# A change to a kernel

A Trainium2 kernel in Tile. Each change is traced through the code before it is run; then its result is given, and at the end why.

## The inputs

From the reference program:

~~~python
D_MODEL = 1024
BATCH = 1
SEQ = 256
DEPTH = 2
CTX_LEN = 256
GRID_W = 64
HEAD_DIM = 64
N_Q_HEADS = 4
N_KV_HEADS = 2
Q_PER_KV = N_Q_HEADS // N_KV_HEADS
Q_W = N_Q_HEADS * HEAD_DIM
KV_W = N_KV_HEADS * HEAD_DIM
FOURIER_GROUPS = 4
FOURIER_GROUP_W = 64
F_W = FOURIER_GROUPS * FOURIER_GROUP_W
N_BRANCH = 4
BRANCH_W = 256
IN_W = 3 * (Q_W + 2 * KV_W) + F_W + N_BRANCH * D_MODEL
Q_BLOCK = 128
WINDOW = 128
NA_KH_MAX = 8
NA_KW = 16
ROPE_THETA = 10000.0
N_EXPERTS = 16
EXPERT_FF = 1024
EC_CAPACITY = 2
N_MOD = 6
DN_ALPHA = (2 * DEPTH) ** 0.25
DN_BETA = (8 * DEPTH) ** -0.25
LN_EPS = 1e-6
RMS_EPS = 1e-6
NEG_INF = -1e30
kernel_name = "hybrid_gated_mixers_ec_moe_dit"
_drawn_inputs = setup_inputs
def setup_inputs(seed: int = 0) -> dict:
    key = jax.random.key(seed)
    ks = jax.random.split(key, 22)
    L, D, E, F = DEPTH, D_MODEL, N_EXPERTS, EXPERT_FF
    def nrm(k, shape, s):
        return jax.random.normal(k, shape, jnp.float32) * s
    return {
        "x": nrm(ks[0], (BATCH, SEQ, D), 1.0),
        "c": nrm(ks[1], (BATCH, D), 1.0),
        "ctx": nrm(ks[2], (BATCH, CTX_LEN, D), 1.0),
        "c_ctx": nrm(ks[3], (D,), 1.0),
        "w_mod": nrm(ks[4], (L, D, N_MOD * D), 0.5 * D ** -0.5),
        "b_mod": nrm(ks[5], (L, N_MOD * D), 0.02),
        "w_in": nrm(ks[6], (L, D, IN_W), D ** -0.5),
        "qk_gain": 1.0 + nrm(ks[7], (L, 2, HEAD_DIM), 0.1),
        "sink_logit": nrm(ks[8], (L, N_Q_HEADS), 0.5),
        "na_rpb": nrm(ks[9], (L, N_Q_HEADS, 2 * NA_KH_MAX - 1, 2 * NA_KW - 1), 0.5),
        "w_branch": nrm(ks[10], (L, N_BRANCH, BRANCH_W, D), DN_BETA * BRANCH_W ** -0.5),
        "w_out": nrm(ks[11], (L, D, D), DN_BETA * D ** -0.5),
        "ln1_g": 1.0 + nrm(ks[12], (L, D), 0.1),
        "ln1_b": nrm(ks[13], (L, D), 0.02),
        "w_router": nrm(ks[14], (L, D, E), D ** -0.5),
        "w_gate": nrm(ks[15], (L, E, D, F), D ** -0.5),
        "w_up": nrm(ks[16], (L, E, D, F), D ** -0.5),
        "w_down": nrm(ks[17], (L, E, F, D), DN_BETA * F ** -0.5),
        "ln2_g": 1.0 + nrm(ks[18], (L, D), 0.1),
        "ln2_b": nrm(ks[19], (L, D), 0.02),
    }
def setup_inputs(seed=0):
    import zlib
    import numpy as np
    out = dict(_drawn_inputs(seed))
    spreads = {}
    factors = {'ctx': 8.0,
     'c_ctx': 4.642,
     'b_mod': 8.0,
     'qk_gain': 8.0,
     'sink_logit': 171.72,
     'na_rpb': 8.0}
    for name, (base, spread) in spreads.items():
        noise = np.random.default_rng([zlib.crc32(name.encode()), seed]).standard_normal(out[name].shape)
        drawn = base * np.exp(spread * noise) if base else spread * noise
        out[name] = __import__('jax').numpy.asarray(drawn.astype(out[name].dtype))
    for name, factor in factors.items():
        out[name] = (out[name] * factor).astype(out[name].dtype)
    return out
~~~

## The kernel

This version passes the check below. Parts that the changes do not touch are left out, as marked.

~~~python
import math
from collections import deque
from contextlib import ExitStack, contextmanager
import concourse.bass as bass
import concourse.tile as tile
from concourse import mybir
from concourse._compat import with_exitstack
F32 = mybir.dt.float32
F32R = mybir.dt.float32r
AF = mybir.ActivationFunctionType
OP = mybir.AluOpType
AX = mybir.AxisListType.X
PSUM = bass.MemoryType.PSUM
D = 1024
S = 256
L = 2
NE = 16
CAP = 32
FF = 1024
NA = 2 * 8 - 1
NB = 2 * 16 - 1
ALPHA = (2 * L) ** 0.25
EPS = 1e-6
GATE0 = 1792
MIX = {"a": (0, 512), "f": (512, 256), "c": (768, 512), "d": (1280, 512)}
BR = {"a": 0, "f": 1, "c": 2, "d": 3}
CONST_COLS = {}
_o = 0
for _n, _w in (("cs", 1024), ("cc", 128), ("sc", 128), ("cos", 128), ("sin", 128),
               ("win", 256), ("nam", 64), ("tri", 128), ("flip", 128), ("iota", 32)):
    CONST_COLS[_n] = (_o, _o + _w)
    _o += _w
N_CONST = _o
def constants():
# ... lines 35 to 46 left out
    for g in range(2):
        s = slice(g * 64, g * 64 + 64)
        cc[s, s] = np.cos(a64) * norm
        sc[s, s] = -np.sin(a64) * norm
# ... lines 51 to 67 left out
    blocks["flip"] = (p[:, None] // 64 * 64 + 63 - p[:, None] % 64 == p[None, :]).astype(f4)
    blocks["iota"] = np.broadcast_to(np.arange(1, 33), (128, 32))
    out = np.empty((128, N_CONST), f4)
    for n, (a, b) in CONST_COLS.items():
        out[:, a:b] = blocks[n]
    sel = (p[:, None] % 32 == np.arange(16)[None, :]).astype(f4)
    return out, np.concatenate([np.eye(128, dtype=f4), sel], 1)
@with_exitstack
def trunk(ctx: ExitStack, tc: tile.TileContext, x, c, ctx_in, c_ctx, w_mod, b_mod, w_in, qk_gain,
          sink_logit, na_rpb, w_branch, w_out, ln1_g, ln1_b, w_router, w_gate, w_up, w_down,
          ln2_g, ln2_b, consts, ident_in, out):
    nc = tc.nc
    V, A, G, T = nc.vector, nc.scalar, nc.gpsimd, nc.tensor
    ctx.enter_context(tc.manual_schedule(engines={mybir.EngineType.SP, mybir.EngineType.Pool}))
    one = ctx.enter_context(tc.tile_pool(name="one", bufs=1))
    pool = ctx.enter_context(tc.tile_pool(name="pool", bufs=1))
    psum = ctx.enter_context(tc.tile_pool(name="psum", bufs=1, space=PSUM))
    N_RAW, N_W8, N_T2 = 4, 8, 7
    N4 = {"b4": 10, "p": 2, "pt": 2}
    def raw_t(shape):
        return pool.tile(shape, F32, name="raw", tag="raw", bufs=N_RAW)
    def w8(shape, dt=F32):
        return pool.tile(shape, dt, name="w8", tag="w8", bufs=N_W8)
    def b4(shape, tag="b4", dt=F32):
        return pool.tile(shape, dt, name=tag, tag=tag, bufs=N4[tag])
    def big(shape, tag, dt=F32):
        return pool.tile(shape, dt, name=tag, tag=tag, bufs=1)
    def t2(shape, dt=F32):
        return pool.tile(shape, dt, name="t2", tag="t2", bufs=N_T2)
    def st(shape, dt=F32):
        return pool.tile(shape, dt, name="st", tag="st", bufs=12)
    def ps_mm(shape=(128, 512)):
        return psum.tile(list(shape), F32, name="mm", tag="mm", bufs=4)
    def ps_t(shape=(128, 512)):
        return psum.tile(list(shape), F32, name="pt", tag="pt", bufs=2)
    def ps_s():
        return psum.tile([128, 2, 512], F32, name="ps", tag="ps", bufs=1)
    def bcast_row(ap, n):
        return bass.AP(tensor=ap.tensor, offset=ap.offset, ap=[[0, 128], [1, n]])
    idsel = one.tile([128, 144], F32, name="idsel")
    A.dma_start(idsel, ident_in)
    ident, sel = idsel[:, 0:128], idsel[:, 128:144]
    csrc = one.tile([16, 128], F32, name="csrc")
    nc.sync.dma_start(csrc[0:8], c.rearrange("o (k p) -> (o k) p", p=128))
    nc.sync.dma_start(csrc[8:16], c_ctx.rearrange("(k p) -> k p", p=128))
    cst = one.tile([128, N_CONST], F32, name="cst")
    def const(n):
        a, b = CONST_COLS[n]
        return cst[:, a:b]
    cs_t = const("cs").rearrange("p (t n) -> p t n", t=2)
    cos_t = const("cos").rearrange("p (t n) -> p t n", t=2)
    sin_t = const("sin").rearrange("p (t n) -> p t n", t=2)
    win_t = const("win").rearrange("p (t n) -> p t n", t=2)
    ones = one.tile([128, 128], F32, name="ones")
    V.memset(ones, 1.0)
    neg_half = one.tile([128, 8], F32, name="nhalf")
    V.memset(neg_half, -0.5)
    c_st = one.tile([128, 8, 38], F32, name="c_st")
    V.memset(c_st, 0.0)
    bT, modT, lnT = [], [], []
    for l in range(L):
        bT.append(one.tile([128, 48], F32, name=f"bT{l}"))
        modT.append(one.tile([128, 12, 4, 2], F32, name=f"modT{l}"))
        lnT.append(one.tile([128, 4, 8], F32, name=f"lnT{l}"))
    affp = one.tile([128, 2, 2, 32], F32, name="affp")
    V.memset(affp, 0.0)
    def load_bias(l):
        bsrc = t2([48, 128])
        G.dma_start(bsrc, b_mod[l].rearrange("(k p) -> k p", p=128))
        p = ps_t([128, 48])
        T.transpose(p, bsrc, ident[0:48, 0:48])
        V.tensor_copy(bT[l], p)
        lsrc = t2([32, 128])
        for n, v in enumerate((ln1_g, ln1_b, ln2_g, ln2_b)):
            G.dma_start(lsrc[8 * n:8 * n + 8], v[l].rearrange("(k p) -> k p", p=128))
        p = ps_t([128, 32])
        T.transpose(p, lsrc, ident[0:32, 0:32])
        V.tensor_copy(lnT[l].rearrange("p n k -> p (n k)"), p)
    def silu_c():
        e = t2([16, 128])
        A.activation(e, csrc, AF.Exp, scale=-1.0)
        V.tensor_scalar(e, e, 1.0, None, op0=OP.add)
        V.reciprocal(e, e)
        V.tensor_mul(e, e, csrc)
        p = ps_t([128, 2, 8])
        T.transpose(p.rearrange("p j k -> p (j k)"), e, ident[0:16, 0:16])
        V.tensor_copy(c_st[:, :, 6:8].rearrange("p k j -> p j k"), p)
    RAW = {}
    def mod_raw(l, ch):
        out_ = []
        for hf in range(2):
            def go(t, hf=hf):
                nc.sync.dma_start(t, w_mod[l, hf * 512:hf * 512 + 512, ch * 512:ch * 512 + 512]
                                  .rearrange("(k p) n -> p k n", p=128))
            out_.append((("mod", l, ch, hf), [128, 4, 512], go))
        return out_
    mrows = {}
    def mod_mm(l, ch):
        q = ch % 4
        p = ps_t()
        for r in range(2):
            for g in range(4):
# ... lines 170 to 172 left out
        if q == 0:
            mrows[l, ch // 4] = t2([128, 512])
            V.tensor_copy(mrows[l, ch // 4], p)
        else:
            m = mrows[l, ch // 4]
            V.tensor_tensor(m, m, p, op=OP.add)
    def mod_tr(l, grp):
        p = ps_t([128, 4, 8])
        for g in range(4):
            T.matmul(p[:, g], mrows[l, grp][:, g * 128:g * 128 + 128], sel[:, 0:8], start=True, stop=True)
        mt = modT[l][:, 4 * grp:4 * grp + 4]
        V.tensor_tensor(mt, p.rearrange("p g (q j) -> p q g j", j=2),
                        bT[l][:, grp * 16:grp * 16 + 16].rearrange("p (q g) -> p q g", g=4).unsqueeze(3)
                        .to_broadcast([128, 4, 4, 2]), op=OP.add)
        for ch in (2, 3, 8, 9):
            if ch // 4 == grp:
                V.tensor_scalar(modT[l][:, ch], modT[l][:, ch], 1.0, None, op0=OP.add)
    AB = {}
    def affine(l, half):
        ab = one.tile([128, 2, 8, 2], F32, name=f"ab{l}{half}")
        sh, sc_ = (modT[l][:, 2 * m:2 * m + 2].rearrange("p c g j -> p (c g) j") for m in (3 * half, 3 * half + 1))
        if l == 0 and half == 0:
            V.tensor_copy(ab[:, 0], sc_)
            V.tensor_copy(ab[:, 1], sh)
        else:
            g_, b_ = (lnT[l][:, 0], lnT[l][:, 1]) if half else (lnT[l - 1][:, 2], lnT[l - 1][:, 3])
            V.tensor_tensor(ab[:, 0], sc_, g_.unsqueeze(2).to_broadcast([128, 8, 2]), op=OP.mult)
            V.tensor_tensor(ab[:, 1], sc_, b_.unsqueeze(2).to_broadcast([128, 8, 2]), op=OP.mult)
            V.tensor_tensor(ab[:, 1], ab[:, 1], sh, op=OP.add)
        AB[l, half] = ab
    def mod_a(l, half, kt, j):
        return AB[l, half][:, 0, kt, j:j + 1]
    def mod_b(l, half, kt, j):
        return AB[l, half][:, 1, kt, j:j + 1]
    gbc = {}
    def g_bcast(l, m, j):
        t = b4([128, D])
        gbc[l, m, j] = t
        for n in range(2):
            p = ps_mm()
            for g in range(4):
                T.matmul(p[:, g * 128:g * 128 + 128],
                         modT[l][:, 2 * m + n, g, j:j + 1].to_broadcast([128, 128]), ident,
                         start=True, stop=True)
            A.activation(t[:, n * 512:n * 512 + 512], p, AF.Copy)
    def in_raw(l, m):
        c0, n = MIX[m]
        res = []
        if m == "f":
            def go(t):
                nc.sync.dma_start(t, w_in[l, :, c0:c0 + n].rearrange("(k p) n -> p k n", p=128))
            return [(("in", l, m, 0), [128, 8, 256], go)]
        for hf in range(2):
            def go(t, hf=hf):
                nc.sync.dma_start(t, w_in[l, hf * 512:hf * 512 + 512, c0:c0 + n]
                                  .rearrange("(k p) n -> p k n", p=128))
            res.append((("in", l, m, hf), [128, 4, 512], go))
        return res
    def gate_raw(l, i, dp):
        c0 = GATE0 + i * D + dp * 256
        def go(t):
            nc.sync.dma_start(t, w_in[l, :, c0:c0 + 256].rearrange("(k p) n -> p k n", p=128))
        return (("gate", l, i, dp), [128, 8, 256], go)
    def wb_raw(l, i):
        def go(t):
            nc.sync.dma_start(t, w_branch[l, i].rearrange("(k p) n -> p k n", p=128))
        return (("wb", l, i), [128, 2, D], go)
    def wo_raw(l, n, hf):
        def go(t):
            nc.sync.dma_start(t, w_out[l, hf * 512:hf * 512 + 512, n * 512:n * 512 + 512]
                              .rearrange("(k p) n -> p k n", p=128))
        return (("wo", l, n, hf), [128, 4, 512], go)
    def ex_raw(l, e, kind, q):
        w = {"g": w_gate, "u": w_up, "d": w_down}[kind]
        def go(t):
            nc.sync.dma_start(t, w[l, e, q * 256:q * 256 + 256, :].rearrange("(k p) n -> p k n", p=128))
        return (("ex", l, e, kind, q), [128, 2, D], go)
    def load_h():
        st_["h"] = []
        for t in range(4):
            h = b4([128, D], "pt" if t % 2 else "p")
            src = x[0] if t < 2 else ctx_in[0]
            nc.sync.dma_start(h, src[(t % 2) * 128:(t % 2) * 128 + 128, :])
            st_["h"].append(h)
    events = []
    def ev(fn, raws=(), lead=None):
        events.append((fn, list(raws)))
# ... lines 260 to 262 left out
    def inorder(*engines):
        with ExitStack() as es:
            for e in engines:
                if e in tail:
                    es.enter_context(tc.issue_after(tail[e]))
            start = len(nc.cur_bb.bb.instructions)
            yield
        for i in nc.cur_bb.bb.instructions[start:]:
            if i.engine in engines:
                tail[i.engine] = i
    def split(key, src, alloc):
        shape = list(src.shape)
        hi, lo = alloc(shape), alloc(shape)
        with inorder(mybir.EngineType.Activation):
            A.activation(hi, src, AF.Copy)
        V.tensor_tensor(lo, src, hi.bitcast(F32), op=OP.subtract)
        split_done[key] = (hi, lo)
    def ws(shape):
        return b4(shape, dt=F32R)
    def wbs(shape, dt=F32R):
        return pool.tile(shape, dt, name="wbs", tag="wbs", bufs=4)
    st_ = {}
    def main(fn, *args):
        with inorder(mybir.EngineType.PE):
            return fn(*args)
    def layer(l):
        last = l == L - 1
        NT = 2 if last else 4
        NTOK = NT * 128
        hs = st_.get("h")
        loc = {}
        def ut_alloc():
            loc["uh"] = [w8([128, 4, 512], F32R) for _ in range(2)]
            loc["ul"] = [w8([128, 4, 512], F32R) for _ in range(2)]
# ... lines 297 to 309 left out
        def uh(kt, a, b):
            return loc["uh"][kt // 4][:, kt % 4, a:b]
        def ul(kt, a, b):
            return loc["ul"][kt // 4][:, kt % 4, a:b]
        def small_loads():
            gq = pool.tile([128, 2, 64], F32, name="gq", tag="gq")
            G.dma_start(gq, bass.AP(tensor=qk_gain.tensor, offset=qk_gain.offset + l * 128, ap=[[0, 128], [1, 128]]))
            loc["gq"] = gq
            snk = pool.tile([128, 2, 4], F32, name="snk", tag="snk")
            G.dma_start(snk[:, 0], bass.AP(tensor=sink_logit.tensor, offset=sink_logit.offset + l * 4, ap=[[0, 128], [1, 4]]))
            V.tensor_scalar(snk[:, 1], snk[:, 0], 8.0, None, op0=OP.mult)
            loc["snk"] = snk
            wr = one.tile([128, 8, 32], F32, name="wr", tag="wr")
            G.memset(wr, 0.0)
            G.dma_start(wr[:, :, 0:NE], w_router[l].rearrange("(k p) e -> p k e", p=128))
            loc["wr"] = wr
# ... lines 326 to 363 left out
        def post_alloc(m):
            qk[m] = (big([128, 4, 512], "q8", F32R), big([128, 3, 512], "k8", F32R))
            vv[m] = pool.tile([128, 4, 128], F32, name="v", tag="v", bufs=1)
        def rope(src, t, nh):
            b = t2([128, 6, 64])[:, 0:nh]
            cb = cos_t[:, t].unsqueeze(1).to_broadcast([128, nh, 64])
            s4 = src.rearrange("p h (f b d) -> p h f b d", f=2, b=2)
            b4_ = b.rearrange("p h (f b d) -> p h f b d", f=2, b=2)
            sn = sin_t[:, t].rearrange("p (f b d) -> p f b d", f=2, b=2)
            for blk in range(2):
                V.tensor_tensor(b4_[:, :, :, blk], s4[:, :, :, 1 - blk],
                                sn[:, :, blk].unsqueeze(1).to_broadcast([128, nh, 2, 16]), op=OP.mult)
            V.tensor_tensor(src, src, cb, op=OP.mult)
            V.tensor_tensor(src, src, b, op=OP.add)
# ... lines 378 to 426 left out
        def br_alloc(m):
            br[BR[m]] = w8([128, 2, 2, NTOK], F32R)
        def br_out(m, src, kv, ts):
            hi, lo = br[BR[m]][:, 0, kv, ts], br[BR[m]][:, 1, kv, ts]
            A.activation(hi, src, AF.Copy)
            V.tensor_tensor(lo, src, hi.bitcast(F32), op=OP.subtract)
        def scores(m, u):
            qT, kT = qk[m]
            s = ps_s()
            def qk_mm(dst, h, t, k0, k1):
                kv = h // 2
                r = slice(64 * kv, 64 * kv + 64)
                ts = slice(t * 128, t * 128 + 128)
                T.matmul(dst, qT[:, h, ts], kT[:, kv, k0:k1], start=True, stop=False)
                T.matmul(dst, qT[r, h, ts], kT[r, 2, k0:k1], start=False, stop=True)
            nm, rs = st([128, 8]), st([128, 8])
            P = b4([128, 2, 512], "p")
# ... lines 444 to 488 left out
        def p_tr(m, u):
            P = loc["P", m, u]
# ... lines 491 to 500 left out
            else:
                pt = b4([128, 2, 2, 2, 128], "pt")
                for kt in range(2):
# ... lines 504 to 508 left out
                    dst = pt[:, kt]
                    (A.activation(dst, p, AF.Copy) if kt else V.tensor_copy(dst, p))
            loc["pt", m, u] = pt
        def pv(m, u):
            pt = loc["pt", m, u]
            if u[0] == "lat":
                _, t, kv = u
                o = ps_t([128, 128])
                for kt in range(4):
                    for hh in range(2):
                        T.matmul(o[hh * 64:hh * 64 + 64], vv[m][:, kt, kv * 64:kv * 64 + 64], pt[:, kt, hh],
                                 start=kt == 0, stop=kt == 3)
                br_out(m, o, kv, slice(t * 128, t * 128 + 128))
            else:
                _, t = u
                o = ps_t([128, 2, 128])
                for kv in range(2):
                    for kt in range(2):
                        for hh in range(2):
                            T.matmul(o[hh * 64:hh * 64 + 64, kv], vv[m][:, 2 + kt, kv * 64:kv * 64 + 64],
                                     pt[:, kt, kv, hh], start=kt == 0, stop=kt == 1)
                br_out(m, o, slice(0, 2), slice(t * 128, t * 128 + 128))
        def units():
            us = [("lat", t, kv) for t in range(2) for kv in range(2)]
            if not last:
                us += [("ctx", t) for t in (2, 3)]
            return us
        def fourier_a(s):
            g = loc["g"]
            AS = b4([128, 2, 512])
            for ct in range(2):
                p = ps_t()
                for t in range(2):
                    T.matmul(p, g[:, 2 * s + t, ct * 128:ct * 128 + 128], cs_t[:, t], start=t == 0, stop=t == 1)
                (A.activation(AS[:, ct], p, AF.Copy) if ct else V.tensor_copy(AS[:, ct], p))
            loc["as", s] = AS
        def fourier_b(s):
            AS = loc["as", s]
            o = ps_t([128, 2, 256])
            for ct in range(2):
                T.matmul(o[:, ct], const("cc"), AS[:, ct, 0:256], start=True, stop=False)
                T.matmul(o[:, ct], const("sc"), AS[:, ct, 256:512], start=False, stop=True)
            br_out("f", o, slice(0, 2), slice(s * 256, s * 256 + 256))
        mg = {}
        def gate_mm(i, dt):
            hi, lo = split_done["gate", l, i, dt]
            p = ps_mm([128, NTOK])
            n = 0
            for kt in range(8):
                for ww, uu in ((hi, uh), (lo, uh), (hi, ul)):
                    T.matmul(p, ww[:, kt], uu(kt, 0, NTOK), start=n == 0, stop=n == 23)
                    n += 1
            loc["gp"] = p
        def prod_mm(i, dt):
            hi, lo = split_done["wb", l, i, dt // 2]
            o = (dt % 2) * 128
            p = ps_mm([128, NTOK])
            n = 0
            for k in range(2):
                for ww, j in ((hi, 0), (lo, 0), (hi, 1)):
                    T.matmul(p, ww[:, k, o:o + 128], br[i][:, j, k], start=n == 0, stop=n == 5)
                    n += 1
            return p
        def gate_post(i, dt, gp, pp):
            e = t2([128, NTOK])
            A.activation(e, gp, AF.Tanh, scale=0.5)
            q = 1024 // NTOK
            if i == ORDER[0]:
                if dt % q == 0:
                    mg[dt // q] = b4([128, q, NTOK])
                V.scalar_tensor_tensor(mg[dt // q][:, dt % q], e, 1.0, pp, op0=OP.add, op1=OP.mult)
            else:
                V.scalar_tensor_tensor(e, e, 1.0, pp, op0=OP.add, op1=OP.mult)
                m = mg[dt // q][:, dt % q]
                G.tensor_tensor(m, m, e, op=OP.add)
        def merged_split(hf):
            hi, lo = w8([128, 4, NTOK], F32R), w8([128, 4, NTOK], F32R)
            loc["mh", hf], loc["ml", hf] = hi, lo
            q = 1024 // NTOK
            for k in range(4):
                dt = 4 * hf + k
                src = mg[dt // q][:, dt % q]
                A.activation(hi[:, k], src, AF.Copy, scale=0.5)
                V.scalar_tensor_tensor(lo[:, k], src, 0.5, hi[:, k].bitcast(F32), op0=OP.mult, op1=OP.subtract)
        def ln_rows(key, g_, b_, scale):
            t = (b4([128, D]), b4([128, D]))
            G.dma_start(t[0], bcast_row(g_, D))
            G.dma_start(t[1], bcast_row(b_, D))
            if scale != 1.0:
                for r in t:
                    G.tensor_scalar(r, r, scale, None, op0=OP.mult)
            loc[key] = t
        def residual(dst, z, key):
            g_, b_ = loc[key]
            G.tensor_tensor(dst, z, g_, op=OP.mult)
            G.tensor_tensor(dst, dst, b_, op=OP.add)
        def y_mm(n, t):
            p = ps_mm()
            k = 0
            for kt in range(8):
                hi, lo = split_done["wo", l, n, kt // 4]
                mh, ml = loc["mh", kt // 4][:, kt % 4], loc["ml", kt // 4][:, kt % 4]
                ts = slice(t * 128, t * 128 + 128)
                for aa, bb in ((mh, hi), (mh, lo), (ml, hi)):
                    T.matmul(p, aa[:, ts], bb[:, kt % 4], start=k == 0, stop=k == 23)
                    k += 1
            return p
        def y_post(n, t, p):
            h = st_["h"][t]
            s = slice(n * 512, n * 512 + 512)
            tmp = t2([128, 512])
            V.tensor_tensor(tmp, p, gbc[l, 2, t // 2][:, s], op=OP.mult)
            if l == 0:
                V.scalar_tensor_tensor(h[:, s], h[:, s], ALPHA, tmp, op0=OP.mult, op1=OP.add)
            else:
                V.tensor_tensor(h[:, s], h[:, s], tmp, op=OP.add)
            if n == 0:
                loc["bn", t] = st([128, 2, 6])
            V.bn_stats(loc["bn", t][:, n], h[:, s])
        def ln_stats(bn):
            ag = st([128, 4])
            V.bn_aggr(ag[:, 0:2], bn)
            V.tensor_scalar(ag[:, 2:3], ag[:, 1:2], EPS, None, op0=OP.add)
            G.tensor_tensor(ag[:, 3:4], ag[:, 2:3], neg_half[:, 0:1], op=OP.pow)
            return ag[:, 0:1], ag[:, 3:4]
        def normalise(h, bn):
            mu, rstd = ln_stats(bn)
            V.tensor_scalar(h, h, mu, rstd, op0=OP.subtract, op1=OP.mult)
        NS = NT // 2
        def route(t):
            z = st_["h"][t]
            s = t // 2
            u = b4([128, 8, 128])
            for hf in range(2):
                p = ps_t([128, 4, 128])
                for k in range(4):
                    kt = 4 * hf + k
                    T.transpose(p[:, k], z[:, kt * 128:kt * 128 + 128], ident)
                for k in range(4):
                    kt = 4 * hf + k
                    if k % 2:
                        A.activation(u[:, kt], p[:, k], AF.Identity, scale=mod_a(l, 1, kt, s), bias=mod_b(l, 1, kt, s))
                    else:
                        V.tensor_scalar(u[:, kt], p[:, k], mod_a(l, 1, kt, s), mod_b(l, 1, kt, s),
                                        op0=OP.mult, op1=OP.add)
            p = ps_mm([128, 128])
            for kt in range(8):
                g = kt % 4
                T.matmul(p[g * 32:g * 32 + 32], loc["wr"][:, kt], u[:, kt], start=kt < 4, stop=kt >= 4)
            part = t2([128, 128])
            A.activation(part, p, AF.Copy)
            lg = ps_t([128, NE])
            T.matmul(lg, part, sel, start=True, stop=True)
            sm, e = st([128, 4]), st([128, NE])
            V.tensor_reduce(sm[:, 0:1], lg, axis=AX, op=OP.max, negate=True)
            A.activation(e, lg, AF.Exp, bias=sm[:, 0:1], accum_out=sm[:, 1:2])
            V.reciprocal(sm[:, 2:3], sm[:, 1:2])
            V.tensor_scalar(affp[:, t % 2, s, 0:NE], e, sm[:, 2:3], None, op0=OP.mult)
        def choose():
            p = ps_t([64, 256])
            for t in range(2):
                T.transpose(p[:, t * 128:t * 128 + 128], affp[:, t].rearrange("p s e -> p (s e)"), ident)
            cur = t2([64, 256])
            V.tensor_copy(cur, p)
            m8 = st([64, 8])
            for r in range(CAP // 8):
                V.max(m8, cur)
                V.match_replace(cur, m8, cur, -1.0)
            V.tensor_scalar(cur, cur, -1.0, None, op0=OP.is_equal)
            p = ps_t([128, 2, 64])
            for t in range(2):
                T.transpose(p[:, t], cur[:, t * 128:t * 128 + 128], ident[0:64, 0:64])
            mk = t2([128, 2, 64])
            V.tensor_copy(mk, p)
            p = ps_t([128, 2, 64])
            T.matmul(p[:, 0], const("tri"), mk[:, 0], start=True, stop=True)
            T.matmul(p[:, 1], ones, mk[:, 0], start=True, stop=False)
            T.matmul(p[:, 1], const("tri"), mk[:, 1], start=False, stop=True)
            V.tensor_tensor(mk, p, mk, op=OP.mult)
            loc["mk"] = mk
        W = 32 * NS
        def onehot(gr):
            if gr == 0:
                o = big([128, 2, NE, W], "q8")
                loc["oh"] = [o[:, 0], o[:, 1]]
            es = slice(4 * gr, 4 * gr + 4)
            for t in range(2):
                for s in range(NS):
                    V.tensor_tensor(loc["oh"][t][:, es, s * 32:s * 32 + 32],
                                    loc["mk"][:, t, s * 32 + 4 * gr:s * 32 + 4 * gr + 4].unsqueeze(2)
                                    .to_broadcast([128, 4, 32]),
                                    const("iota").unsqueeze(1).to_broadcast([128, 4, 32]), op=OP.is_equal)
        def gather(gr, hf):
            if hf == 0:
                loc["xs", gr] = [b4([128, 4, 4, W]) for g in range(2)]
            xs = loc["xs", gr]
            e0 = 4 * gr + 2 * hf
            for k4 in range(2):
                p = ps_mm([128, 4, NS, 2, 32])
                for q in range(4):
                    kt = 4 * k4 + q
                    for s in range(NS):
                        for t in range(2):
                            T.matmul(p[:, q, s], st_["h"][2 * s + t][:, kt * 128:kt * 128 + 128],
                                     loc["oh"][t][:, e0:e0 + 2, s * 32:s * 32 + 32],
                                     start=t == 0, stop=t == 1)
                for q in range(4):
                    kt = 4 * k4 + q
                    for s in range(NS):
                        dst = xs[k4][:, q, 2 * hf:2 * hf + 2, s * 32:s * 32 + 32]
                        if (q + s) % 2:
                            A.activation(dst, p[:, q, s], AF.Identity, scale=mod_a(l, 1, kt, s),
                                         bias=mod_b(l, 1, kt, s))
                        else:
                            V.tensor_scalar(dst, p[:, q, s], mod_a(l, 1, kt, s), mod_b(l, 1, kt, s),
                                            op0=OP.mult, op1=OP.add)
        def scat_mat(gr):
            ow = t2([128, NS, 2, 4, 32])
            for s in range(NS):
                for t in range(2):
                    G.tensor_tensor(ow[:, s, t], loc["oh"][t][:, 4 * gr:4 * gr + 4, s * 32:s * 32 + 32],
                                    affp[:, t, s, 4 * gr:4 * gr + 4].unsqueeze(2).to_broadcast([128, 4, 32]),
                                    op=OP.mult)
            p = ps_t([128, NS, 2, 128])
            for s in range(NS):
                for t in range(2):
                    T.transpose(p[:, s, t], ow[:, s, t].rearrange("p e c -> p (e c)"), ident)
            sm = wbs([128, NS, 2, 128], F32)
            A.activation(sm, p, AF.Copy)
            loc["sm", gr] = sm
            y = big([128, NS, D], "k8")
            loc["y", gr] = [y[:, s] for s in range(NS)]
        moe = {}
        def swiglu(n, pg, pu):
            a = t2([n, 512])
            A.activation(a, pg, AF.Tanh, scale=0.5)
            V.scalar_tensor_tensor(a, a, 1.0, pg, op0=OP.add, op1=OP.mult)
            V.scalar_tensor_tensor(a, a, 0.5, pu, op0=OP.mult, op1=OP.mult)
            return a
        def gu0(e):
            xs = loc["xs", e // 4]
            pg, pu = ps_mm(), ps_mm()
            for kt in range(8):
                for kind, p in (("g", pg), ("u", pu)):
                    w = RAW["ex", l, e, kind, kt // 2]
                    for fh in range(2):
                        T.matmul(p[fh * 64:fh * 64 + 64], xs[kt // 4][:, kt % 4, e % 4],
                                 w[:, kt % 2, fh * 512:fh * 512 + 512], start=kt == 0, stop=kt == 7)
            return swiglu(128, pg, pu)
        def down0(e, a):
            p = ps_t([128, 4, 128])
            for q in range(4):
                T.transpose(p[:, q], a[:, q * 128:q * 128 + 128], ident)
            hT = t2([128, 4, 128])
            A.activation(hT, p, AF.Copy)
            pd = ps_mm()
            for f in range(8):
                w = RAW["ex", l, e, "d", f // 2]
# ... lines 767 to 777 left out
        def gu1(e):
            xs = loc["xs", e // 4]
            p = ps_mm()
            for kt in range(8):
                for j, kind in enumerate(("g", "u")):
                    w = RAW["ex", l, e, kind, kt // 2]
                    for fh in range(2):
                        r = j * 64 + fh * 32
                        T.matmul(p[r:r + 32], xs[kt // 4][:, kt % 4, e % 4],
                                 w[:, kt % 2, fh * 512:fh * 512 + 512], start=kt == 0, stop=kt == 7)
            return swiglu(64, p[0:64], p[64:128])
        def down1(e, a):
            p = ps_t([128, 4, 64])
            for q in range(4):
                T.transpose(p[:, q], a[:, q * 128:q * 128 + 128], ident[0:64, 0:64])
            hT = t2([128, 4, 64])
            A.activation(hT, p, AF.Copy)
            pd = ps_mm([128, 256])
            for f in range(8):
                w = RAW["ex", l, e, "d", f // 2]
# ... lines 798 to 802 left out
            for dq in range(4):
                V.tensor_tensor(loc["y", e // 4][0][r:r + 32, dq * 256:dq * 256 + 256], pd[dq * 32:dq * 32 + 32],
                                gbc[l, 5, 0][dq * 32:dq * 32 + 32, dq * 256:dq * 256 + 256], op=OP.mult)
        def scat(gr):
            for s in range(NS):
                for t in range(2):
                    p = ps_s()
                    for dh in range(2):
                        T.matmul(p[:, dh], loc["sm", gr][:, s, t], loc["y", gr][s][:, dh * 512:dh * 512 + 512],
                                 start=True, stop=True)
                    pv_ = p.rearrange("p a b -> p (a b)")
                    m = moe[2 * s + t]
                    V.tensor_tensor(m, m, pv_, op=OP.add)
        def moe_start(t):
            moe[t] = b4([128, D])
            residual(moe[t], st_["h"][t], "ln1")
        def moe_end(t):
            h = moe[t]
            bn = st([128, 2, 6])
            for n in range(2):
                V.bn_stats(bn[:, n], h[:, n * 512:n * 512 + 512])
# ... lines 824 to 828 left out
            for n in range(2):
                s = slice(n * 512, n * 512 + 512)
                V.scalar_tensor_tensor(h[:, s], h[:, s], mu, g_[:, s], op0=OP.subtract, op1=OP.mult)
                V.scalar_tensor_tensor(h[:, s], h[:, s], rstd, b_[:, s], op0=OP.mult, op1=OP.add)
                nc.sync.dma_start(out[0, t * 128:t * 128 + 128, s], h[:, s])
        ORDER = (1, 0, 2, 3)
        fill = deque()
        def f_(fn, raws=(), mark=None):
            fill.append((fn, list(raws), mark))
        marks = set()
        def run_fill(n):
            for _ in range(n):
                if fill:
                    fn, raws, mark = fill.popleft()
                    ev(fn, raws)
                    if mark:
                        marks.add(mark)
        def until(mark):
            while mark not in marks:
                run_fill(1)
# ... lines 849 to 852 left out
                def go(k=k):
                    if k == 0:
                        br_alloc(m)
                    if 1 <= k <= n:
                        p_tr(m, us[k - 1])
                    if k >= 2:
                        pv(m, us[k - 2])
                    if k < n:
                        scores(m, us[k])
                f_(go, mark=("br", BR[m]) if k == n + 1 else None)
        if l == 0:
            def start():
                silu_c()
                load_bias(0)
# ... lines 867 to 874 left out
        for kt in range(8):
# ... lines 876 to 878 left out
        else:
            def base():
                ln_rows("ln0", ln2_g[l - 1], ln2_b[l - 1], ALPHA)
                for t in range(2):
                    residual(st_["h"][t], st_["h"][t], "ln0")
            ev(base)
        ev(small_loads)
# ... lines 886 to 891 left out
        def filler(n):
            run_fill(n)
            if modq:
                ll, ch = modq.popleft()
                if (ll, ch) == (1, 0):
                    ev(lambda: load_bias(1))
                ev(lambda: mod_mm(ll, ch), mod_raw(ll, ch))
                if ch % 4 == 3:
                    ev(lambda: mod_tr(ll, ch // 4))
        def proj(m):
            rs = {r[0][3]: r for r in in_raw(l, m)}
            n = MIX[m][1]
            def sp(kp):
                key = ("in", l, m, 0 if m == "f" else kp // 2)
                k0 = 2 * kp if m == "f" else 2 * (kp % 2)
                need = [rs[key[3]]] if kp == 0 or (m != "f" and kp == 2) else []
                ev(lambda: split(("in", l, m, kp), RAW[key][:, k0:k0 + 2], ws), need)
            if m != "f":
# ... lines 910 to 917 left out
            if m == "f":
                ev(br_alloc_f)
                for s in range(NS):
                    ev(lambda s=s: fourier_a(s))
                    ev(lambda s=s: fourier_b(s))
                marks.add(("br", 1))
            else:
                for t in range(4):
# ... lines 926 to 928 left out
        def br_alloc_f():
            br_alloc("f")
# ... lines 931 to 933 left out
            def sp(dt):
                dp, d2 = divmod(dt, 2)
                r = gate_raw(l, i, dp)
                if dt == 0:
                    ev(lambda: None, [wb_raw(l, i)])
                ev(lambda: split(("gate", l, i, dt), RAW[r[0]][:, :, d2 * 128:d2 * 128 + 128], ws),
                   [] if d2 else [r])
                if d2 == 0:
                    ev(lambda: split(("wb", l, i, dp), RAW["wb", l, i][:, :, dp * 256:dp * 256 + 256], wbs))
            sp(0)
            for dt in range(8):
                def unit(dt=dt):
                    main(gate_mm, i, dt)
                    pp = main(prod_mm, i, dt)
                    prev, pend[0] = pend[0], (i, dt, loc["gp"], pp)
                    if prev:
                        gate_post(*prev)
                if dt < 7:
                    sp(dt + 1)
                ev(unit)
                filler(1)
            def flush():
                prev, pend[0] = pend[0], None
                gate_post(*prev)
            ev(flush)
        proj("a")
        proj("f")
        gate(1)
        proj("c")
        gate(0)
        f_(bias_table)
        proj("d")
        gate(2)
        gate(3)
        while fill:
            run_fill(1)
        if l == 0:
            ev(load_h)
        def prep():
            for j in range(NS):
                g_bcast(l, 2, j)
            affine(l, 1)
        ev(prep)
        ev(lambda: merged_split(0))
        def sp_wo(n, hf):
            r = wo_raw(l, n, hf)
            ev(lambda: split(r[0], RAW[r[0]], lambda sh: w8(sh, F32R)), [r])
        for hf in range(2):
            sp_wo(0, hf)
        ev(lambda: merged_split(1))
        yp = [None]
        def y_done(n, t, p):
            y_post(n, t, p)
            if n == 1:
                normalise(st_["h"][t], loc["bn", t])
                route(t)
        for n in range(2):
            for t in range(NT):
                def unit(n=n, t=t):
                    p = main(y_mm, n, t)
                    prev, yp[0] = yp[0], (n, t, p)
                    if prev:
                        y_done(*prev)
                ev(unit)
                if n == 0 and t == NT - 1:
                    for hf in range(2):
                        sp_wo(1, hf)
        def y_last():
            y_done(*yp[0])
            choose()
            onehot(0)
            gather(0, 0)
            scat_mat(0)
        ev(y_last)
        def moe_prep():
            for j in range(NS):
                g_bcast(l, 5, j)
            ln_rows("ln1", ln1_g[l], ln1_b[l], ALPHA)
            for t in range(NT):
                moe_start(t)
        gu, down = (gu1, down1) if last else (gu0, down0)
        for e in range(NE):
            gus = [ex_raw(l, e, k, q) for q in range(4) for k in ("g", "u")]
            ds = [ex_raw(l, e, "d", q) for q in range(4)]
            box = {}
            gr = e // 4
            def s1(e=e, box=box):
                box["a"] = gu(e)
            ev(s1, gus)
            if e == 0:
                ev(lambda: gather(0, 1))
                ev(moe_prep)
            if e % 4 == 0 and e:
                ev(lambda gr=gr: scat(gr - 1))
            if e % 4 == 1 and e < 12:
                ev(lambda gr=gr: onehot(gr + 1))
                ev(lambda gr=gr: scat_mat(gr + 1))
                ev(lambda gr=gr: gather(gr + 1, 0))
            if e % 4 == 2 and e < 12:
                ev(lambda gr=gr: gather(gr + 1, 1))
            def s2(e=e, box=box):
                down(e, box["a"])
            ev(s2, ds)
        if last:
            ev(lambda: ln_rows("ln2", ln2_g[l], ln2_b[l], 1.0))
        ev(lambda: scat(3))
        for t in range(NT):
            ev(lambda t=t: moe_end(t))
        def finish():
            st_["h"] = [moe[t] for t in range(NT)]
            if not last:
                affine(l + 1, 0)
        ev(finish)
    for l in range(L):
        layer(l)
    LEAD = 16
    flat = [(j, r) for j, (fn, rs) in enumerate(events) for r in rs]
    pos, used, n_ex = 0, 0, 0
    for j, (fn, rs) in enumerate(events):
        used += len(rs)
        while pos < min(len(flat), used + LEAD):
            key, shape, go = flat[pos][1]
            if key[0] == "ex" and ("wo", key[1], 1, 1) not in split_done:
                break
            if shape is None:
                go(None)
            else:
                if key[0] == "ex":
                    ring = n_ex % (N_RAW + N_W8)
                    n_ex += 1
                    RAW[key] = raw_t(shape) if ring < N_RAW else w8(shape)
                else:
                    n_ex = 0
                    RAW[key] = raw_t(shape)
                go(RAW[key])
            pos += 1
        fn()
_INS = ['x', 'c', 'ctx', 'c_ctx', 'w_mod', 'b_mod', 'w_in', 'qk_gain', 'sink_logit', 'na_rpb', 'w_branch',
        'w_out', 'ln1_g', 'ln1_b', 'w_router', 'w_gate', 'w_up', 'w_down', 'ln2_g', 'ln2_b']
_OUTS = [((1, 256, 1024), 'float32')]
def kernel(**inputs):
    import numpy as _np
    import concourse.bacc as _bacc
    import concourse.tile as _tile
    from concourse import mybir as _mybir
    from concourse.bass_utils import run_bass_kernel_spmd as _run
# ... lines 1080 to 1082 left out
    for name, a in [(n, _np.ascontiguousarray(inputs[n])) for n in _INS] + [("consts", tables), ("eye", eye)]:
        arrays[f"in_{name}_dram"] = a
        args.append(nc.dram_tensor(f"in_{name}_dram", a.shape, _mybir.dt.from_np(a.dtype), kind="ExternalInput").ap())
    for i, (shape, dtype) in enumerate(_OUTS):
        dt = _mybir.dt.from_np(_np.dtype(dtype))
        args.append(nc.dram_tensor(f"out_{i}_dram", shape, dt, kind="ExternalOutput").ap())
# ... lines 1089 to 1094 left out
~~~

## The check

Each version is built for the chip and then run in the instruction-level simulator with its race detector on. The run must end, and the outputs must be finite and agree with the reference within bounds. A version can fail by a data race, a semaphore race, a deadlock, NaN or inf, wrong values, a read of memory that it has not written, or a refusal by the build. The simulator fills memory that was never written with NaN and refuses most reads of bytes that still belong to an earlier tile. Tile gives a tile its slot at its first write; tiles of one tag take their slots in the order in which the code first writes them, while other ready work may be reordered; a deadlock over slots is found when the kernel is built.

## Change 1, to the kernel above

~~~diff
--- before.py
+++ after.py
@@ -107,7 +107,7 @@
     idsel = one.tile([128, 144], F32, name="idsel")
     A.dma_start(idsel, ident_in)
     ident, sel = idsel[:, 0:128], idsel[:, 128:144]
-    csrc = one.tile([16, 128], F32, name="csrc")
+    csrc = t2([16, 128])
     nc.sync.dma_start(csrc[0:8], c.rearrange("o (k p) -> (o k) p", p=128))
     nc.sync.dma_start(csrc[8:16], c_ctx.rearrange("(k p) -> k p", p=128))
     cst = one.tile([128, N_CONST], F32, name="cst")
@@ -664,69 +664,67 @@
             A.activation(e, lg, AF.Exp, bias=sm[:, 0:1], accum_out=sm[:, 1:2])
             V.reciprocal(sm[:, 2:3], sm[:, 1:2])
             V.tensor_scalar(affp[:, t % 2, s, 0:NE], e, sm[:, 2:3], None, op0=OP.mult)
-        def choose():
-            p = ps_t([64, 256])
+        def choose(s):
+            p = ps_t([32, 256])
             for t in range(2):
-                T.transpose(p[:, t * 128:t * 128 + 128], affp[:, t].rearrange("p s e -> p (s e)"), ident)
-            cur = t2([64, 256])
+                T.transpose(p[:, t * 128:t * 128 + 128], affp[:, t, s], ident)
+            cur = t2([32, 256])
             V.tensor_copy(cur, p)
-            m8 = st([64, 8])
+            m8 = st([32, 8])
             for r in range(CAP // 8):
                 V.max(m8, cur)
                 V.match_replace(cur, m8, cur, -1.0)
             V.tensor_scalar(cur, cur, -1.0, None, op0=OP.is_equal)
-            p = ps_t([128, 2, 64])
+            p = ps_t([128, 2, 32])
             for t in range(2):
-                T.transpose(p[:, t], cur[:, t * 128:t * 128 + 128], ident[0:64, 0:64])
-            mk = t2([128, 2, 64])
+                T.transpose(p[:, t], cur[:, t * 128:t * 128 + 128], ident[0:32, 0:32])
+            mk = pool.tile([128, 2, 32], F32, name="mk", tag="mk", bufs=2)
             V.tensor_copy(mk, p)
-            p = ps_t([128, 2, 64])
+            p = ps_t([128, 2, 32])
             T.matmul(p[:, 0], const("tri"), mk[:, 0], start=True, stop=True)
             T.matmul(p[:, 1], ones, mk[:, 0], start=True, stop=False)
             T.matmul(p[:, 1], const("tri"), mk[:, 1], start=False, stop=True)
             V.tensor_tensor(mk, p, mk, op=OP.mult)
-            loc["mk"] = mk
+            loc["mk", s] = mk
         W = 32 * NS
-        def onehot(gr):
-            if gr == 0:
-                o = big([128, 2, NE, W], "q8")
-                loc["oh"] = [o[:, 0], o[:, 1]]
-            es = slice(4 * gr, 4 * gr + 4)
+        def onehot(gr, s):
+            if s == 0:
+                loc["oh", gr] = t2([128, NS, 2, 4, 32])
             for t in range(2):
-                for s in range(NS):
-                    V.tensor_tensor(loc["oh"][t][:, es, s * 32:s * 32 + 32],
-                                    loc["mk"][:, t, s * 32 + 4 * gr:s * 32 + 4 * gr + 4].unsqueeze(2)
-                                    .to_broadcast([128, 4, 32]),
-                                    const("iota").unsqueeze(1).to_broadcast([128, 4, 32]), op=OP.is_equal)
-        def gather(gr, hf):
-            if hf == 0:
+                V.tensor_tensor(loc["oh", gr][:, s, t],
+                                loc["mk", s][:, t, 4 * gr:4 * gr + 4].unsqueeze(2).to_broadcast([128, 4, 32]),
+                                const("iota").unsqueeze(1).to_broadcast([128, 4, 32]), op=OP.is_equal)
+        def gather(gr, s):
+            if s == 0:
                 loc["xs", gr] = [b4([128, 4, 4, W]) for g in range(2)]
             xs = loc["xs", gr]
-            e0 = 4 * gr + 2 * hf
+            p = ps_s()
+            for t in range(2):
+                for n in range(2):
+                    T.matmul(p[:, n], loc["oh", gr][:, s, t].rearrange("p e c -> p (e c)"),
+                             st_["h"][2 * s + t][:, n * 512:n * 512 + 512], start=t == 0, stop=t == 1)
+            if s == 0:
+                loc["rows"] = big([128, NS, 2, 512], "q8")
+            rows = loc["rows"][:, s]
+            V.tensor_copy(rows[:, 0], p[:, 0])
+            A.activation(rows[:, 1], p[:, 1], AF.Copy)
             for k4 in range(2):
-                p = ps_mm([128, 4, NS, 2, 32])
+                p = ps_t([128, 4, 4, 32])
+                for q in range(4):
+                    T.transpose(p[:, q].rearrange("p e c -> p (e c)"), rows[:, k4, q * 128:q * 128 + 128], ident)
                 for q in range(4):
                     kt = 4 * k4 + q
-                    for s in range(NS):
-                        for t in range(2):
-                            T.matmul(p[:, q, s], st_["h"][2 * s + t][:, kt * 128:kt * 128 + 128],
-                                     loc["oh"][t][:, e0:e0 + 2, s * 32:s * 32 + 32],
-                                     start=t == 0, stop=t == 1)
-                for q in range(4):
-                    kt = 4 * k4 + q
-                    for s in range(NS):
-                        dst = xs[k4][:, q, 2 * hf:2 * hf + 2, s * 32:s * 32 + 32]
-                        if (q + s) % 2:
-                            A.activation(dst, p[:, q, s], AF.Identity, scale=mod_a(l, 1, kt, s),
-                                         bias=mod_b(l, 1, kt, s))
-                        else:
-                            V.tensor_scalar(dst, p[:, q, s], mod_a(l, 1, kt, s), mod_b(l, 1, kt, s),
-                                            op0=OP.mult, op1=OP.add)
+                    dst = xs[k4][:, q, :, s * 32:s * 32 + 32]
+                    if q % 2:
+                        A.activation(dst, p[:, q], AF.Identity, scale=mod_a(l, 1, kt, s), bias=mod_b(l, 1, kt, s))
+                    else:
+                        V.tensor_scalar(dst, p[:, q], mod_a(l, 1, kt, s), mod_b(l, 1, kt, s),
+                                        op0=OP.mult, op1=OP.add)
         def scat_mat(gr):
             ow = t2([128, NS, 2, 4, 32])
             for s in range(NS):
                 for t in range(2):
-                    G.tensor_tensor(ow[:, s, t], loc["oh"][t][:, 4 * gr:4 * gr + 4, s * 32:s * 32 + 32],
+                    G.tensor_tensor(ow[:, s, t], loc["oh", gr][:, s, t],
                                     affp[:, t, s, 4 * gr:4 * gr + 4].unsqueeze(2).to_broadcast([128, 4, 32]),
                                     op=OP.mult)
             p = ps_t([128, NS, 2, 128])
@@ -986,7 +984,10 @@
             y_post(n, t, p)
             if n == 1:
                 normalise(st_["h"][t], loc["bn", t])
-                route(t)
+        def pick(s):
+            choose(s)
+            onehot(0, s)
+            gather(0, s)
         for n in range(2):
             for t in range(NT):
                 def unit(n=n, t=t):
@@ -994,15 +995,20 @@
                     prev, yp[0] = yp[0], (n, t, p)
                     if prev:
                         y_done(*prev)
+                    if n == 1 and t >= 2:
+                        route(t - 2)
+                        if t == 3:
+                            route(1)
+                            pick(0)
                 ev(unit)
                 if n == 0 and t == NT - 1:
                     for hf in range(2):
                         sp_wo(1, hf)
         def y_last():
             y_done(*yp[0])
-            choose()
-            onehot(0)
-            gather(0, 0)
+            for t in range(NT - 2, NT):
+                route(t)
+            pick(NS - 1)
             scat_mat(0)
         ev(y_last)
         def moe_prep():
@@ -1021,16 +1027,14 @@
                 box["a"] = gu(e)
             ev(s1, gus)
             if e == 0:
-                ev(lambda: gather(0, 1))
                 ev(moe_prep)
             if e % 4 == 0 and e:
                 ev(lambda gr=gr: scat(gr - 1))
-            if e % 4 == 1 and e < 12:
-                ev(lambda gr=gr: onehot(gr + 1))
-                ev(lambda gr=gr: scat_mat(gr + 1))
-                ev(lambda gr=gr: gather(gr + 1, 0))
-            if e % 4 == 2 and e < 12:
-                ev(lambda gr=gr: gather(gr + 1, 1))
+            if 0 < e % 4 <= NS and e < 12:
+                ev(lambda gr=gr, s=e % 4 - 1: onehot(gr + 1, s))
+                ev(lambda gr=gr, s=e % 4 - 1: gather(gr + 1, s))
+                if e % 4 == NS:
+                    ev(lambda gr=gr: scat_mat(gr + 1))
             def s2(e=e, box=box):
                 down(e, box["a"])
             ev(s2, ds)
~~~

### Trace

1. Hunks in order.
- `csrc` moves from pool `one` to tag t2 (7 slots).
- `choose(s)`: per stream, 32 partitions; `mk` gets tag "mk", bufs 2, [128,2,32]; key `("mk", s)`.
- `onehot(gr, s)`: `oh` moves from tag q8 to a t2 tile [128,NS,2,4,32] per group.
- `gather(gr, s)`: one-hot as stationary operand into `ps_s()` (two banks), `rows` on tag q8, VectorE copy of bank 0, ScalarE copy of bank 1, transposes into `ps_t`, affine into `xs`.
- `scat_mat` reads `loc["oh", gr][:, s, t]`.
- `route` leaves `y_done`; `pick(s)` is new.
- `unit` calls `route(t - 2)`, and at t = 3 `route(1)` and `pick(0)`.
- `y_last` routes the last two tiles, then `pick(NS - 1)`.
- The expert loop orders `onehot`, `gather`, `scat_mat` by `e % 4`.

2. `csrc`: two DMAs write rows 0:8 and 8:16; `silu_c` reads it twice and takes `e` from t2. Then `bsrc`, `lsrc`: four t2 tiles of 7. The slot is released after `V.tensor_mul(e, e, csrc)`. The printed lines show no later reader; lines 867 to 878 and `mod_mm` are left out.

3. Is each `h[t]` normalised before `route`? Layer 0, NT = 4, n = 1. Unit t=0: `y_done(0,3)`. Unit t=1: `y_done(1,0)` normalises h0. Unit t=2: normalises h1, `route(0)`. Unit t=3: normalises h2, `route(1)`, then `route(1)` again, then `pick(0)`. `y_last`: normalises h3, `route(2)`, `route(3)`, `pick(1)`. Every route follows its `normalise`. The second `route(1)` reads the same h1 and rewrites `affp[:, 1, 0, 0:NE]` with the same values; its matmuls open with `start=kt < 4` on a fresh tile. It costs time only. `choose(0)` needs `affp[:, 0, 0]` and `affp[:, 1, 0]`, both written. Layer 1, NT = 2: `t >= 2` never holds; `y_last` normalises h1 (h0 in unit t=1), routes 0 and 1, calls `pick(0)`; `s == 0` allocates `oh`, `xs`, `rows`.

4. PSUM slots around `pick(0)`. Tag mm has 4 slots; `y_mm(1,3)` is held until `y_last`, `route` takes one more and frees it at `A.activation(part, p, AF.Copy)`. `gather` uses no mm slot now. `ps_s` (bufs 1) is freed by the two `rows` copies, which depend on nothing written later. Banks stay 4 + 2 + 2 = 8.

5. `choose(s)` values. `affp[:, t, s]` is [128,32], contiguous; columns 16:32 are zero from `V.memset(affp, 0.0)`. The transpose gives [32,128] per t; four rounds mark 32 tokens per row. Back-transpose [32,128] to [128,32] with `ident[0:32, 0:32]`. In the prefix sum, the group on `p[:, 0]` ends before `p[:, 1]` starts, so the bank-wide clear hits no open group. `onehot` reads columns `4*gr:4*gr+4`, at most 15, matching the old `s*32 + 4*gr`. `mk` for s = 0 and 1 both live to `onehot(3, s)`: two tiles, two slots; layer 1 takes a slot after those reads.

6. `gather` accumulation. The groups for n = 0 and n = 1 are interleaved (t outer). Do they clear each other? The Trainium skill, "PSUM — Partial Sum Buffer", states that a first matmul clears the written bits of the 2 KiB bank holding its output, and only that bank. `ps_s` is [128,2,512] fp32, so `p[:, 0]` and `p[:, 1]` are separate banks. The two evacuating engines also read separate banks. Stationary operand: [128 tokens, (e c) = 128], contiguous in the tile; moving 512 columns. Result rows[(e c), d]. `rows[:, k4, q*128:...]` is d = k4·512 + q·128 = kt·128 with kt = 4·k4 + q. The transpose gives [d, (e c)], [128,4,4,32] = 512 fp32, one bank. `dst` is [128,4,32] at columns s·32, as `gu0` reads `xs[kt // 4][:, kt % 4, e % 4]`, W wide. An empty slot cannot occur differently from before, since the one-hot is the same. The mixed VectorE and ScalarE reads of one `ps_t` tile are ordered by Tile's same-bank tracking.

7. Tag q8, bufs 1. `rows` is allocated at `s == 0`, size at most 2·2·512·4 = 8192 bytes, equal to the qT tile. Its readers are the transposes of the same group; s = 1 writes the same tile's other half. The next group's `rows` waits on those transposes only. qT readers ended in `scores`.

8. Tag t2, 7 slots, each at most NS·2·4·32·4 = 2048 bytes as for `ow`. Layer 0: `oh0` is written in unit t=3 and held to `scat_mat(0)`. Between: `tmp`, `part` twice, `cur`, `ow`; each ends before the next few are taken. Expert loop, layer 0: e=1: `a1`, `oh1`, `hT1`; e=2: `a2`, `ow` in `scat_mat(1)`, `hT2`. Peak 3 or 4. The slot count suffices if any free slot may be taken; `oh0` sees five later allocations and `oh1` three before its last read, under 7 even in ring order. The tail of `down0` and lines near the end of `down1` are left out.

9. Tag b4, 10 slots, layer 0. Of the two `gbc[l,2]` tiles, `gbc[l,2,0]` is live until the `y_post` of n = 1, t = 1 and `gbc[l,2,1]` until the last `y_post`. `mg` tiles are freed by `merged_split`. `pick(0)` takes two `xs` after `u` tiles are read; `route(2)`, `route(3)` add one each: at most 5 or 6. At e=0: xs0 2, `gbc[l,5]` 2, ln1 rows 2, moe 4 = 10; ln1 frees after `moe_start`. At e=1: xs1 2 brings 8 + 2 = 10, with `rows` off this tag. xs0 frees at `gu(3)`, xs2 is taken at e=5. `h` sits on tags p and pt. Layer 1: h0, h1 in b4 plus xs 2, gbc 1, ln1 2, moe 2 = 9; at e=1: 2 + 2 + 2 + 1 + 2 = 9. Allocation points match the old `gather(gr + 1, 0)` at `e % 4 == 1`.

10. `scat_mat(gr+1)` allocates `y` on tag k8, bufs 1, first written in `down(4(gr+1))`, after `scat(gr)` in program order at that e. `sm` uses wbs, 4 slots. Layer 0: s=0 at e%4=1, s=1 and `scat_mat` at e%4=2, for e = 1,2; 5,6; 9,10. Layer 1: all at e = 1, 5, 9. `xs[gr+1]` is complete before `gu(4(gr+1))`. `residual(moe[t], h[t])` leaves `h` unchanged for later gathers.

11. SBUF: tag mk adds 2·256 = 512 bytes per partition; `csrc` gives back 128·4 = 512 bytes. Net zero.

12. Weighing. No certain fault appears. The repeated `route(1)` is redundant but gives equal values. The riskiest new access is the interleaved accumulation in `gather`, closed by `p[:, n]` naming separate banks of `ps_s`; next are the b4 count at exactly 10 and a slot cycle through the early `pick(0)`. The forecast is a pass.

Verdict before the run: it passes the check (chance of passing: 80 in 100).

### Result

The version passed the check.

## Why change 1 passed

A near version deadlocked:

~~~text
DeadlockException: Deadlock detected!
Tile b4_4654 (needed by I-4655, InstTensorCopy from kernel.py::707) is waiting for a slot of tag 'b4' (without tag= or offset=, a tile's tag is its name) of pool 'pool' (bufs=10); all of that tag's slots are held by b4_4159, b4_4160, b4_4392, b4_4405, b4_4424, b4_4427, b4_4430, b4_4433, b4_4529, b4_4530.
Tile w8_4601 (needed by I-4602, InstDMACopy from kernel.py::248) is waiting for a slot of tag 'w8' (without tag= or offset=, a tile's tag is its name) of pool 'pool' (bufs=8); all of that tag's slots are held by w8_4480, w8_4482, w8_4484, w8_4486, w8_4593, w8_4595, w8_4597, w8_4599.
[cut]
~~~

From that version to this one:

~~~diff
--- before.py
+++ after.py
@@ -704,5 +704,7 @@
                     T.matmul(p[:, n], loc["oh", gr][:, s, t].rearrange("p e c -> p (e c)"),
                              st_["h"][2 * s + t][:, n * 512:n * 512 + 512], start=t == 0, stop=t == 1)
-            rows = b4([128, 2, 512])
+            if s == 0:
+                loc["rows"] = big([128, NS, 2, 512], "q8")
+            rows = loc["rows"][:, s]
             V.tensor_copy(rows[:, 0], p[:, 0])
             A.activation(rows[:, 1], p[:, 1], AF.Copy)
~~~

The tightest resource is tag b4: `N4 = {"b4": 10, ...}`. In layer 0, `gather(1, 0)` at e = 1 runs while two `xs` tiles of group 0, two `gbc[l, 5]` tiles and four `moe` tiles are held. It then takes two `xs` tiles for group 1: 2 + 2 + 4 + 2 = 10. All ten are still held at `gather(1, 1)` at e = 2.

The near version adds `rows = b4([128, 2, 512])` in every `gather`. At e = 1 it is first written before the new `xs` tiles and is released before the second of them is written, so it fits; at e = 2 it is an eleventh tile. The message shows b4_4654, needed by the InstTensorCopy at line 707, which the diff shows to be `V.tensor_copy(rows[:, 0], p[:, 0])`, waiting while ten b4 tiles hold every slot.

The deciding rule comes from the message: a tile waits while all `bufs` slots of its tag are held. Group 0's `xs` are released only after `gu(3)`, which is issued after the gather. By the write order within a tag, the mm tiles of `gu0(3)` follow `pd` of `down0(2)`, whose `hT` comes from a `ps_t` tile that follows the transposes that read `rows`; this chain is read from the code, and the matmuls into `pd` are left out. The cut message does not print the full cycle. The deadlock is found at build, so no program results.

The passing version takes `rows` from `big([128, NS, 2, 512], "q8")`. That slot is free because `oh` moved to t2 and the qT readers in `scores` are done. Its size is 2·2·512·4 = 8192 bytes, equal to qT's 4·512·4. A chip run is not run.

The trace in hindsight. Step 9 decided it: b4 reaches exactly 10 at e = 1 "with `rows` off this tag". Step 7 showed q8 free. Step 12 ranked the interleaved `gather` accumulation first; the near run shows the b4 count was the sharper risk. The count of three in step 8 holds, since the printed t2 tiles taken after `oh1` and before its last read are `hT1`, `a2` and `ow`. Steps 2 and 8 rested on left-out lines of `mod_mm`, `down0` and `down1`. The pass settles those and the slot-cycle doubt for build and simulator only.

To carry over. When a change adds a scratch tile inside a loop that prefetches the next group, count the tiles of its tag that are live at that allocation against `bufs`. If the tag is already full, check whether any holder can be released without work that is issued later.
